# A change to a kernel

A Trainium2 kernel in raw Bass. Each change is traced through the code before it is run; then its result is given, and at the end why.

## The inputs

From the reference program:

~~~python
D_MODEL = 1024
BATCH = 1
SEQ = 1024
DEPTH = 1
DEC_BATCH = 1
DEC_SEQ = 32
PAST_LEN = 256
CHUNK = 64
N_META = 16
A_HEADS = 8
A_KV_HEADS = 2
A_GROUP = A_HEADS // A_KV_HEADS
A_HEAD_DIM = 64
A_Q = A_HEADS * A_HEAD_DIM
A_KV = A_KV_HEADS * A_HEAD_DIM
IDX_HEADS = 8
IDX_DIM = 64
IDX_Q = IDX_HEADS * IDX_DIM
TOPK_MAX = 256
Q_BLOCK = 128
B_HEADS = 4
B_KEY_DIM = 128
B_VAL_DIM = 128
B_KW = B_HEADS * B_KEY_DIM
B_WIDTH = B_HEADS * B_VAL_DIM
REC_BLOCK = 16
D_FF = 2816
ALPHA = (2.0 * DEPTH) ** 0.25
BETA = (8.0 * DEPTH) ** -0.25
LN_EPS = 1e-5
RMS_EPS = 1e-6
NEG_INF = -1e30
IN_SPLIT = (A_Q, A_KV, A_KV, IDX_Q, IDX_DIM, IDX_HEADS, B_KW, B_KW, B_WIDTH, B_WIDTH, D_MODEL, D_MODEL)
IN_TOTAL = A_Q + 2 * A_KV + IDX_Q + IDX_DIM + IDX_HEADS + 2 * B_KW + 2 * B_WIDTH + 2 * D_MODEL
kernel_name = 'hybrid_dsa_hgrn2_streaming_step'
_drawn_inputs = setup_inputs
def setup_inputs(seed: int = 0) -> dict:
    key = jax.random.key(seed)
    ks = iter(jax.random.split(key, 64))
    def nrm(shape, scale=1.0):
        return jax.random.normal(next(ks), shape, jnp.float32) * scale
    din = D_MODEL ** -0.5
    in_scales = (din, din, din * BETA, din, din, din, din, din, din * BETA, din, din, din)
    w_in = jnp.concatenate([nrm((DEPTH, D_MODEL, n), s) for n, s in zip(IN_SPLIT, in_scales)], axis=-1)
    return {
        'x_prompt': nrm((BATCH, SEQ, D_MODEL)),
        'x_sample': nrm((DEC_BATCH, DEC_SEQ, D_MODEL)),
        'cache_k': nrm((DEPTH, DEC_BATCH, PAST_LEN, A_KV_HEADS, A_HEAD_DIM)),
        'cache_v': nrm((DEPTH, DEC_BATCH, PAST_LEN, A_KV_HEADS, A_HEAD_DIM), BETA),
        'cache_kidx': nrm((DEPTH, DEC_BATCH, PAST_LEN, IDX_DIM)),
        'state_hgrn': nrm((DEPTH, DEC_BATCH, B_HEADS, B_KEY_DIM, B_VAL_DIM), 0.5),
        'meta': nrm((N_META, D_MODEL)),
        'ln1_g': 1.0 + nrm((DEPTH, D_MODEL), 0.02),
        'ln1_b': nrm((DEPTH, D_MODEL), 0.02),
        'ffn1_wg': nrm((DEPTH, D_MODEL, D_FF), din),
        'ffn1_wu': nrm((DEPTH, D_MODEL, D_FF), din),
        'ffn1_wd': nrm((DEPTH, D_FF, D_MODEL), (D_FF ** -0.5) * BETA),
        'w_in': w_in,
        'lb_param': nrm((DEPTH + 1, B_KW), 0.1),
        'g_norm': 1.0 + nrm((DEPTH, B_HEADS, B_VAL_DIM), 0.02),
        'w_a_proj': nrm((DEPTH, A_Q, D_MODEL), (A_Q ** -0.5) * BETA),
        'w_b_proj': nrm((DEPTH, B_WIDTH, D_MODEL), (B_WIDTH ** -0.5) * BETA),
        'w_out': nrm((DEPTH, D_MODEL, D_MODEL), din * BETA),
        'ln2_g': 1.0 + nrm((DEPTH, D_MODEL), 0.02),
        'ln2_b': nrm((DEPTH, D_MODEL), 0.02),
        'ffn2_wg': nrm((DEPTH, D_MODEL, D_FF), din),
        'ffn2_wu': nrm((DEPTH, D_MODEL, D_FF), din),
        'ffn2_wd': nrm((DEPTH, D_FF, D_MODEL), (D_FF ** -0.5) * BETA),
        'ln3_g': 1.0 + nrm((DEPTH, D_MODEL), 0.02),
        'ln3_b': nrm((DEPTH, D_MODEL), 0.02),
    }
def setup_inputs(seed=0):
    import zlib
    import numpy as np
    out = dict(_drawn_inputs(seed))
    spreads = {}
    factors = {'cache_k': 5.162,
     'cache_v': 3.524,
     'cache_kidx': 3.097,
     'state_hgrn': 3.796,
     'g_norm': 33.451,
     'ln2_g': 7.743,
     'ln2_b': 16.633,
     'ln3_g': 22.963,
     'ln3_b': 23.809}
    for name, (base, spread) in spreads.items():
        noise = np.random.default_rng([zlib.crc32(name.encode()), seed]).standard_normal(out[name].shape)
        drawn = base * np.exp(spread * noise) if base else spread * noise
        out[name] = __import__('jax').numpy.asarray(drawn.astype(out[name].dtype))
    for name, factor in factors.items():
        out[name] = (out[name] * factor).astype(out[name].dtype)
    return out
~~~

## The kernel

This version passes the check below. Parts that the changes do not touch are left out, as marked.

~~~python
import math
from contextlib import ExitStack
import concourse.bass as bass
from concourse import mybir
F32 = mybir.dt.float32
F32R = mybir.dt.float32r
BF16 = mybir.dt.bfloat16
I32 = mybir.dt.int32
ALU = mybir.AluOpType
ACT = mybir.ActivationFunctionType
AX = mybir.AxisListType
P = 128
D = 1024
KD = D // P
N_META, SEQ, DEC, PAST = 16, 1024, 32, 256
LP = N_META + SEQ
T = LP + DEC
# ... lines 18 to 20 left out
CW = 384
# ... lines 22 to 25 left out
HEADS, DH = 8, 64
# ... lines 27 to 31 left out
BH, DK = 4, 128
# ... lines 33 to 45 left out
def product3(pe, out, w_hi, w_lo, x_hi, x_lo, first, last):
    pe.matmul(out, w_hi, x_hi, start=first, stop=False)
    pe.matmul(out, w_hi, x_lo, start=False, stop=False)
    return pe.matmul(out, w_lo, x_hi, start=False, stop=last)
BASE = 16512
class Core:
    IDENT, Y, H_HI, H_LO = 0, 512, 34816, 69120
    UP_RAW, UP_HI, UP_LO, DN_RAW, DN_HI, DN_LO = 103424, 119808, 136192, 152576, 160768, 168960
    HID_HI, HID_LO, GATE, PROD, NORM, SPARE, END = 177152, 185728, 194304, 197376, 200448, 210304, 212832
# ... lines 55 to 60 stand in the diff
        self.sems.append(self.nc.alloc_semaphore(name=name))
        return self.sems[-1]
# ... lines 63 to 66 left out
    def at(self, offset, name, shape, dtype=F32):
        return self.nc.alloc_sbuf_tensor_at(name, shape, dtype, offset=BASE + offset)
    def ps(self, stack, name, shape):
        return stack.enter_context(self.nc.psum_tensor(name, shape, F32))
# ... lines 71 to 75 left out
        at = self.next
# ... lines 77 to 80 left out
    t0, n = TT[tile]
# ... lines 82 to 90 left out
class Load:
# ... lines 92 to 94 left out
        self.c, self.dram = c, dram
# ... lines 96 to 115 left out
        t0, n = TT[t]
# ... lines 117 to 129 left out
        t0, n = TT[t]
# ... lines 131 to 135 left out
    def rests(self, dve, t):
        dve.wait_ge(self.hi_done, t + 1)
        dve.wait_ge(self.y_done, t + 1)
        dve.tensor_tensor(self.cols(self.c.h_lo, t), self.cols(self.c.y, t), self.cols(self.c.h_hi, t).bitcast(F32),
                          ALU.subtract).then_inc(self.lo_done, 1)
class Norm:
# ... lines 142 to 150 left out
            c.sem(f"{name}_{n}") for n in ("gb", "ones", "mean", "centred", "sq", "var", "sd", "rstd",
                                           "scaled", "shifted", "hi", "lo"))
# ... lines 153 to 157 left out
        t0, w = CHUNKS[n]
        return t[:, k0:k1, t0:t0 + w]
    def bank(self, n):
# ... lines 161 to 194 left out
    def heads(self, act, n):
        for q in range(2):
            act.wait_ge(self.scaled, 2 * n + q + 1)
            for k in range(4 * q, 4 * q + 4):
                y = self.cols(self.c.y, n, k, k + 1)
                act.activation(y, y, ACT.Identity, bias=self.beta[:, k:k + 1],
                               scale=self.gamma[:, k:k + 1]).then_inc(self.shifted, 1)
            act.wait_ge(self.shifted, KD * n + 4 * q + 4)
            act.activation(self.cols(self.c.h_hi, n, 4 * q, 4 * q + 4), self.cols(self.c.y, n, 4 * q, 4 * q + 4),
                           ACT.Copy).then_inc(self.hi_done, 1)
    def constants(self, pool):
        pool.memset(self.ones[:], 1.0 / D).then_inc(self.ones_set, 1)
        pool.memset(self.eps[:], self.eps_value).then_inc(self.ones_set, 1)
    def rests(self, dve, n):
        for q in range(2):
            dve.wait_ge(self.hi_done, 2 * n + q + 1)
            dve.tensor_tensor(self.cols(self.c.h_lo, n, 4 * q, 4 * q + 4), self.cols(self.c.y, n, 4 * q, 4 * q + 4),
                              self.cols(self.c.h_hi, n, 4 * q, 4 * q + 4).bitcast(F32), ALU.subtract).then_inc(self.lo_done, 1)
# ... lines 213 to 228 left out
class Ffn:
# ... lines 230 to 232 left out
    def __init__(self, c, st, dram, name):
# ... lines 234 to 237 left out
        at = lambda o, n, s, d=F32: c.at(o, f"{name}_{n}", s, d)
        sem = lambda n: c.sem(f"{name}_{n}")
        self.up_raw = at(c.UP_RAW, "up_raw", [P, 2, KD, 2 * P])
        self.up_hi = at(c.UP_HI, "up_hi", [P, 2, 2, KD, P], F32R)
        self.up_lo = at(c.UP_LO, "up_lo", [P, 2, 2, KD, P], F32R)
# ... lines 243 to 246 left out
        ps = [c.ps(st, f"{name}_ps{'gu'[m]}{i}", [P, 512]) for i in range(3) for m in range(2)]
# ... lines 248 to 250 left out
        self.up_in, self.dn_in = sem("up_in"), sem("dn_in")
        self.up_hi_done, self.up_lo_done, self.dn_hi_done, self.dn_lo_done = sem("uphi"), sem("uplo"), sem("dnhi"), sem("dnlo")
        self.up_mm, self.dn_mm = sem("up_mm"), sem("dn_mm")
# ... lines 254 to 269 left out
    def split_up(self, act, i, j, used):
        if used == "none":
            act.wait_ge(self.up_first[j], 32)
        else:
            if j == 0:
                act.wait_ge(self.up_in, i * 32)
            act.wait_ge(self.up_mm, 5 if used == "chunk" else i * 6 + (3 * j - 3))
        act.activation(self.up_hi[:, j], self.up_view(j), ACT.Copy).then_inc(self.up_hi_done, 1)
# ... lines 278 to 296 left out
    def rest_up(self, eng, i, j):
        eng.wait_ge(self.up_hi_done, i * 2 + (j + 1))
        eng.tensor_tensor(self.up_lo[:, j], self.up_view(j), self.up_hi[:, j].bitcast(F32), ALU.subtract).then_inc(self.up_lo_done, 1)
# ... lines 300 to 311 left out
    def up_half(self, pe, x, j, n, m, banks=3):
        t0, w = CHUNKS[n]
        ps = (self.ps_gate, self.ps_up)[m][x % banks]
# ... lines 315 to 330 left out
        t0, w = CHUNKS[n]
# ... lines 332 to 356 left out
        t0, w = CHUNKS[n]
# ... lines 358 to 371 left out
        t0, w = CHUNKS[n]
# ... lines 373 to 393 left out
    norm = Norm(c, "ln1", (f.ps_gate[2], f.ps_up[2]), 4.0 * LN_EPS)
# ... lines 395 to 508 left out
class LastNorm:
    PAIR = [2, 2, 2, 0, 1, 2, 0, 1, 2]
# ... lines 511 to 514 left out
        self.c, self.dram, self.name = c, dram, name
# ... lines 516 to 528 left out
         self.bias_done) = (c.sem(f"{name}_{n}") for n in ("gb", "eps", "t1", "stat", "aggr", "sqrt", "recip", "norm", "scaled",
                                                          "shift", "bias"))
# ... lines 531 to 548 left out
        t0, n = TT[t]
# ... lines 550 to 557 left out
    def constants(self, pool):
        pool.memset(self.eps[:], 4.0 * LN_EPS).then_inc(self.eps_set, 1)
# ... lines 560 to 615 left out
class QueryStack:
    def __init__(self, c, name, stack, pairs):
        self.stack, self.pairs = stack, pairs
        self.hi_done, self.lo_done, self.crossed = (c.sem(f"{name}_{n}") for n in ("qhi", "qlo", "qx"))
# ... lines 620 to 624 left out
    def heads(self, act, n, tile):
        for here, _, head, cols, q in self.parts(n, tile):
            act.activation(self.stack[here, head, cols], q, ACT.Copy).then_inc(self.hi_done, 1)
    def rests(self, dve, n, tile):
        for i, (here, _, head, cols, q) in enumerate(self.parts(n, tile)):
            dve.wait_ge(self.hi_done, 4 * n + i + 1)
            dve.tensor_tensor(q, q, self.stack[here, head, cols].bitcast(F32), ALU.subtract).then_inc(self.lo_done, 1)
        for i, (_, there, head, cols, q) in enumerate(self.parts(n, tile)):
            dve.wait_ge(self.lo_done, 4 * n + i + 1)
            dve.tensor_copy(self.stack[there, head, cols], q).then_inc(self.crossed, 1)
def product_stacked(pe, out, queries, k_hi, k_lo):
    pe.matmul(out, queries, k_hi, start=True, stop=False)
    return pe.matmul(out, queries, k_lo, start=False, stop=True)
class Projection:
# ... lines 639 to 647 left out
        self.ps = ps
        self.loaded = [c.sem(f"{name}_loaded{i}") for i in range(2)]
        self.hi_done, self.lo_done, self.mm, self.drained = (
            c.sem(f"{name}_{n}") for n in ("hi_done", "lo_done", "mm", "drained"))
        F = self.FIRST
        order = [(n, i) for i in range(3) for n in range(F)] + [(n, i) for n in range(F, len(tiles)) for i in range(3)]
        self.at = {x: k for k, x in enumerate(order)}
# ... lines 655 to 657 left out
        for col, m, at in self.tiles[n]:
# ... lines 659 to 672 left out
    def multiply(self, pe, n, i):
        t0, w = CHUNKS[i]
        m = self.at[n, i]
        pe.wait_ge(self.lo_done, n + 1)
        if m >= self.banks:
            pe.wait_ge(self.drained, m - self.banks + 1)
        for k in range(KD):
            mm = product3(pe, self.ps[m % self.banks][:, 0:w], self.hi[self.buffer(n)][:, k, :], self.lo[self.buffer(n)][:, k, :],
                          self.c.h_hi[:, k, t0:t0 + w], self.c.h_lo[:, k, t0:t0 + w], k == 0, k == KD - 1)
        mm.then_inc(self.mm, 1)
    def drain(self, act, n, i, outs, func=ACT.Copy, scale=1.0):
        t0, w = CHUNKS[i]
        m = self.at[n, i]
        act.wait_ge(self.mm, m + 1)
        act.activation(outs[:, t0:t0 + w], self.ps[m % self.banks][:, 0:w], func, scale=scale).then_inc(self.drained, 1)
# ... lines 688 to 690 left out
    at, out = 0, {}
# ... lines 692 to 697 left out
SP = {"aq": 0, "ga": 4, "gb": 12, "bg": 20}
# ... lines 699 to 706 stand in the diff
    chunks = [("P", n) for n in range(3 * STEP_TILES)]
# ... lines 708 to 718 left out
class Decay:
# ... lines 720 to 722 left out
        self.c, self.dram = c, dram
# ... lines 724 to 732 left out
        sem = lambda n: c.sem(f"rc_{n}")
# ... lines 734 to 743 left out
    def constants(self, pool):
        keep, causal = self.keep, self.causal
        pool.memset(keep[:], 1.0).then_inc(self.cst, 1)
        pool.memset(causal[:], 1.0).then_inc(self.cst, 1)
        pool.wait_ge(self.cst, 2)
        pool.memset(self.per_block(keep)[:, :, 0:1], 0.0).then_inc(self.cst, 1)
        pool.memset(keep[:, LP:LP + 1], 0.0).then_inc(self.cst, 1)
        pool.affine_select(out=causal[:], in_=causal[:], compare_op=ALU.is_ge, fill=0.0, base=0,
                           pattern=[[1, RB]], channel_multiplier=-1).then_inc(self.cst, 1)
# ... lines 753 to 769 left out
        h, t0 = self.quarters[n % self.NQ]
# ... lines 771 to 781 left out
    def sums(self, dve, h):
        fx, kk, rest, d, g = self.fx, self.kk, self.rest, self.d, self.g
        b_mid, b_end, NRT = self.b_mid, self.b_end, self.NRT
        base = 7 * h
# ... lines 786 to 802 left out
        if h == BH - 1:
            base = 7 * BH
# ... lines 805 to 809 left out
        h, t0 = self.quarters[n % self.NQ]
# ... lines 811 to 813 left out
class Recurrence:
    NRT = NRB + 1
    def __init__(self, c, dram, decay, banks, sb):
        self.c, self.dram = c, dram
# ... lines 818 to 822 left out
        sem = lambda n: c.sem(f"rc_{n}")
# ... lines 824 to 840 left out
        t0, w = self.span(n)
# ... lines 842 to 847 left out
        t0, w = self.span(n)
# ... lines 849 to 853 left out
        t0, w = self.span(n)
# ... lines 855 to 861 left out
        t0, w = self.span(n)
# ... lines 863 to 869 left out
        t0, w = self.span(n)
# ... lines 871 to 886 left out
        t0, w = self.span(n)
# ... lines 888 to 899 left out
        t0, w = self.span(n)
# ... lines 901 to 921 left out
    def keep_out(self, dve, n):
        t0, w = self.span(n)
        dve.wait_ge(self.out_mm, n + 1)
# ... lines 925 to 931 stand in the diff
    NI, NTL = 5, len(tiles)
    FIRST_BI = PROJECTED.index(("bi", 0))
# ... lines 934 to 939 stand in the diff
    banks = [c.ps(st, f"{n}", [P, 512]) for n in ("ixp_ps0", "ixp_ps1", "ixp_ps2", "ixp_ps3", "ix_ps0", "ix_ps1", "ix_ps2", "ix_misc")]
    pr = Projection(c, "ixp", dram["w_in"], tiles, banks[0:4])
    ps_s, ps_misc = banks[4:7], banks[7]
    low = Region(c, 139328, c.DN_RAW)
    scratch, dist = low.take("ix_scratch", [P, 2 * LP]), low.take("ix_dist", [P, LP])
# ... lines 945 to 953 left out
    u, flip, trial, take = (spare.take(f"ix_{n}", [P, NB], I32) for n in ("u", "flip", "trial", "take"))
# ... lines 955 to 961 stand in the diff
    halves = (slice(0, DH), slice(DH, P))
    by_tokens = [(src, dst, TT[t:t + 4], t) for src, dst in ((c.ak, c.k_tok), (c.av, c.v_tok)) for t in range(0, len(TT), 4)]
    ka_hi_done, ka_lo_done, tok_mm, tok_done, tok_out = (sem(n) for n in ("kahi", "kalo", "tok_mm", "tok", "tok_out"))
    queries = QueryStack(c, "ix", c.q_stack, [(2 * j, 2 * j + 1) for j in range(4)])
    k_hi_done, k_lo_done, ks_hi_done, ks_lo_done = (sem(n) for n in ("khi", "klo", "kshi", "kslo"))
    ki_turned, ki_done, ki_out = sem("ki_turned"), sem("ki_done"), sem("ki_out")
    kidx_in, wi_turned, wi_done, kidx_mm, ks_done, k_crossed = (
# ... lines 969 to 976 stand in the diff
        for h in range(HEADS):
# ... lines 978 to 986 stand in the diff
    def scores(b, rows):
        at, keys = SCORE_AT[b]
        return c.score[0:rows, at:at + keys]
    @block.sync
    def _(sp):
        norm.load(sp, dram)
        sp.wait_ge(f.up_lo_done, 2 * GROUPS)
        pr.load(sp, 0)
        pr.load(sp, 1)
        for half in range(2):
            sp.dma_start(kidx_rows[:, :, half * DH:(half + 1) * DH],
# ... lines 998 to 1000 left out
        for n in range(3):
# ... lines 1002 to 1013 stand in the diff
# ... lines 1014 to 1017 left out
    def _(pool):
        pr.split_lo(pool, 0)
# ... lines 1020 to 1027 stand in the diff
            pr.split_lo(pool, n)
    @block.tensor
    def _(pe):
        norm.ready(pe, 0)
        pe.wait_ge(f.prod_done, 6 * GROUPS)
        pr.multiply(pe, 0, 0)
# ... lines 1034 to 1048 left out
        for n in range(2):
            mm = pe.transpose(ps_misc[:, P * (n + 1):P * (n + 2)], kidx_rows[:, n, :], c.ident[:])
        mm.then_inc(kidx_mm, 1)
        pr.wait_drained(pe, NI - 1)
        for b in list(range(1, NB)) + ["s"]:
# ... lines 1054 to 1062 stand in the diff
        pe.wait_ge(k_crossed, 2)
# ... lines 1064 to 1066 left out
        for n, (b, h, k0, w) in enumerate(units):
# ... lines 1068 to 1070 left out
            product_stacked(pe, ps_s[n % 3][:, 0:w], c.q_stack[:, h, at:at + QB], hi[:, k0:k0 + w],
# ... lines 1072 to 1078 stand in the diff
            if what == "P":
                pr.multiply(pe, FIRST_STEP + n // 3, n % 3)
# ... lines 1081 to 1088 left out
    def _(act):
        act.wait_ge(f.up_lo_done, 2 * GROUPS)
# ... lines 1091 to 1094 left out
        act.wait_ge(f.up_mm, 6 * GROUPS)
        pr.split_hi(act, 2)
# ... lines 1097 to 1111 stand in the diff
            if n == 4:
# ... lines 1113 to 1120 stand in the diff
            if kind == "f":
                pr.drain(act, n, i, c.y[:, j, :])
            elif kind in ("ak", "av"):
                pr.drain(act, n, i, c.ak if kind == "ak" else c.av)
            elif kind == "rq":
                pr.drain(act, n, i, c.rq[:, j, :], ACT.Silu)
            elif kind == "bi":
# ... lines 1128 to 1148 stand in the diff
                    pr.drain(act, n, i, out, ACT.Silu if kind == "bg" else ACT.Sigmoid)
                if i == 2:
                    pr.wait_drained(act, n)
# ... lines 1152 to 1157 stand in the diff
            act.wait_ge(s_mm, n + 1)
            if n >= 3:
                act.wait_ge(acc_done, n - 2)
# ... lines 1161 to 1167 stand in the diff
                dc.decay(act, s_mm, len(units))
        for what, n in order:
            if what == "P":
                drain(FIRST_STEP + n // 3, n % 3)
# ... lines 1172 to 1175 left out
            elif what == "K":
                act.wait_ge(dc.scaled, 2 * dc.NQ)
# ... lines 1178 to 1186 stand in the diff
        norm.scale(dve, 1)
        norm.centre(dve, 2)
        norm.rests(dve, 1)
# ... lines 1190 to 1196 stand in the diff
        dve.tensor_copy(ks_t[0:DH, PAST:NS], ik[:, LP:T]).then_inc(ks_done, 1)
        dve.tensor_copy(ks_t[DH:P, PAST:NS], ik[:, LP:T]).then_inc(ks_done, 1)
        dve.wait_ge(k_hi_done, 1)
        dve.tensor_tensor(k_lo[0:DH], ik, k_hi[0:DH].bitcast(F32), ALU.subtract).then_inc(k_lo_done, 1)
        dve.tensor_copy(k_hi[DH:P], k_hi[0:DH]).then_inc(k_crossed, 1)
        dve.wait_ge(k_lo_done, 1)
        dve.tensor_copy(k_lo[DH:P], k_lo[0:DH]).then_inc(k_crossed, 1)
# ... lines 1204 to 1206 left out
        dve.tensor_tensor(ks_lo[:], ks_t[:], ks_hi[:].bitcast(F32), ALU.subtract).then_inc(ks_lo_done, 1)
        dve.wait_ge(wi_turned, 1)
        scale = DH ** -0.5 * HEADS ** -0.5
        turned = ps_s[2][:].rearrange("p (b x) -> p b x", x=DH)
        dve.tensor_scalar(wi[:, 1:NB, :], turned[:, 0:NB - 1, 0:HEADS], scale, None, ALU.mult).then_inc(wi_done, 1)
# ... lines 1212 to 1218 stand in the diff
            m, col = (DEC, NB) if b == "s" else (QB, b)
# ... lines 1220 to 1224 left out
            else:
                dve.wait_ge(acc_done, index[(b, h - 1, k0)] + 1)
# ... lines 1227 to 1235 left out
        done = [0]
# ... lines 1237 to 1273 left out
        base = done[0]
# ... lines 1275 to 1295 left out
        done[0] = base + 31 * per
# ... lines 1297 to 1303 left out
        for n, b, rows in blocks:
# ... lines 1305 to 1317 left out
            settled()
# ... lines 1319 to 1325 stand in the diff
            if what == "e":
                dc.scale_quarter(dve, n)
            elif what == "K":
                for g in range(2):
                    here, there = halves[g], halves[1 - g]
                    dve.wait_ge(ka_hi_done, g + 1)
                    dve.tensor_tensor(c.ka_lo[here, g, :], c.ak[here, 0:LP], c.ka_hi[here, g, :].bitcast(F32),
                                      ALU.subtract).then_inc(ka_lo_done, 1)
# ... lines 1334 to 1348 left out
def pass_order(att_blocks, n_rec):
# ... lines 1350 to 1363 left out
    rec = [("k", 0), ("v", 0), ("u", 0)]
    for m in range(n_rec):
# ... lines 1366 to 1372 stand in the diff
            out.append(rec[done])
            done += 1
        while done == len(rec) and normed < len(norm) * min(1, (i / len(att) - REC_SHARE) / (NORM_SHARE - REC_SHARE)):
            out.append(norm[normed])
            normed += 1
# ... lines 1378 to 1389 left out
def mixers(c, dram):
# ... lines 1391 to 1420 left out
    with ExitStack() as st:
# ... lines 1422 to 1426 left out
        sem = lambda n: c.sem(f"mx_{n}")
# ... lines 1428 to 1433 left out
        qhi_done, qlo_done, crossed, khi_done, klo_done, k_crossed = (
# ... lines 1435 to 1445 left out
        kv_mm, kv_done, s_mm, peak_done, bias_done, exp_done, t_mm, t_done, o_mm, inv_done, otok_done = (
# ... lines 1447 to 1449 left out
        sq, rms = (c.y[:, k:k + 2, :].rearrange("p a t -> p (a t)")[:, 0:3 * CW].rearrange("p (n t) -> p n t", n=3)
                   for k in (4, 6))
        ps_n = [c.ps(st, f"mx_n{i}", [P, 512]) for i in range(3)]
        r = Recurrence(c, dram, c.decay, ps_n, sb)
        gate_in, cst, aq_in = sem("gate"), sem("cst"), [sem(f"aq_in{i}") for i in range(3)]
        sq_done, r_mm, rms_done, rinv_done, on_done, gated, gate_scaled = (
# ... lines 1456 to 1461 stand in the diff
            def _(sp):
                r.load_state(sp)
                for part, spans in enumerate(((0, Q1), (LP, T), (Q1, LP))):
                    for a, z in (spans,):
                        sp.dma_start(c.aq[:, :, a:z], c.spill[SP["aq"]:SP["aq"] + 4, :, a:z].rearrange("n p t -> p n t")).then_inc(aq_in[part], 16)
                    if part == 0:
                        sp.dma_start(ck_tok[:], dram["cache_k"].rearrange("(n p) m -> p n m", p=P)).then_inc(cache_in, 16)
                        sp.dma_start(cv_tok[:, 0:2, :], dram["cache_v"].rearrange("(n p) m -> p n m", p=P)).then_inc(cache_in, 16)
# ... lines 1470 to 1475 stand in the diff
                pool.memset(ones[:], 1.0 / DK).then_inc(cst, 1)
                pool.memset(eps[:], RMS_EPS).then_inc(cst, 1)
                pool.wait_ge(cst, 2)
                normed = 0
                for what, n in order:
                    if what == "Q" and n >= 1:
                        q0, m = blocks[n][0:2]
                        pool.wait_ge(gated, normed)
                        pool.wait_ge(crossed, 2 * n - 2)
                        for g_ in range(2):
# ... lines 1486 to 1488 left out
                            pool.tensor_tensor(q, q, stack[halves[g_], n % 2, 4 * g_:4 * g_ + 4, 0:m].bitcast(F32),
                                               ALU.subtract).then_inc(qlo_done, 1)
                        pool.wait_ge(qlo_done, 2 * n)
                        for g_ in range(2):
                            pool.wait_ge(crossed, 2 * n - 2 + g_)
# ... lines 1494 to 1499 stand in the diff
                        pool.wait_ge(crossed, 2 * stacked)
# ... lines 1501 to 1504 left out
                        normed = n + 1
            @block.tensor
            def _(pe):
                def cache():
                    pe.wait_ge(cache_in, 32)
                    for m, (src, dst, rows) in enumerate(prep):
                        if m >= 2:
                            pe.wait_ge(kv_done, m - 1)
# ... lines 1513 to 1602 left out
            def _(act):
# ... lines 1604 to 1638 left out
                for what, n in act_order(order):
# ... lines 1640 to 1650 left out
                    elif what == "Q":
                        make_stack(n)
                        if n == 1:
                            act.wait_ge(kv_done, len(prep) + 1)
                            for g_ in range(2):
                                act.activation(ks_hi[halves[g_], g_, :], ks_t[halves[g_], :], ACT.Copy).then_inc(khi_done, 1)
# ... lines 1657 to 1660 left out
                    elif what == "X":
                        q0, m = blocks[n][0:2]
                        x = turn_at["X", n]
# ... lines 1664 to 1669 stand in the diff
                            if n >= 1:
# ... lines 1671 to 1673 left out
            def _(dve):
                r.sample_state_grown(dve)
                def stack_rests(b):
                    q0, m = blocks[b][0:2]
                    for g_ in range(2):
                        q = c.aq[halves[g_], :, q0:q0 + m]
                        dve.wait_ge(qhi_done, 2 * b + g_ + 1)
                        dve.tensor_tensor(q, q, stack[halves[g_], b % 2, 4 * g_:4 * g_ + 4, 0:m].bitcast(F32),
                                          ALU.subtract).then_inc(first_qlo_done, 1)
                    for g_ in range(2):
                        dve.wait_ge(first_qlo_done, g_ + 1)
                        dve.tensor_copy(stack[halves[1 - g_], b % 2, 4 * g_:4 * g_ + 4, 0:m],
                                        c.aq[halves[g_], :, q0:q0 + m]).then_inc(first_crossed, 1)
# ... lines 1687 to 1699 left out
                        dve.wait_ge(t_mm, turn_at["T", n - LOOK - 1] + ((keys_tiles(n - LOOK - 1) + 3) // 4))
# ... lines 1701 to 1757 left out
def back(c, block, dram, st):
# ... lines 1759 to 1761 left out
    at = lambda o, n, s, d=F32: c.at(o, f"mo_{n}", s, d)
    sem = lambda n: c.sem(f"mo_{n}")
    outs = (c.aq, c.rq)
    x_hi, x_lo = at(c.H_HI, "x_hi", [P, 2, 4, T], F32R), at(c.H_LO, "x_lo", [P, 2, 4, T], F32R)
    up_raw, dn_raw = at(c.DN_RAW, "up_raw", [P, KD, P]), at(c.DN_RAW + 4096, "dn_raw", [P, KD, P])
    up_hi, up_lo = at(c.UP_LO, "up_hi", [P, 2, KD, P], F32R), at(c.UP_LO + 8192, "up_lo", [P, 2, KD, P], F32R)
    mix_hi, mix_lo = at(c.DN_HI, "mix_hi", [P, 2, 2, CW], F32R), at(c.DN_HI + 6144, "mix_lo", [P, 2, 2, CW], F32R)
# ... lines 1769 to 1775 stand in the diff
    up_in, dn_in = sem("up_in"), sem("dn_in")
    sig_in = [sem(f"sig_in{n}") for n in range(3)]
    y_in = sem("y_in")
    x_hi_done, x_lo_done, up_hi_done, up_lo_done, dn_hi_done, dn_lo_done = (
        sem(n) for n in ("xhi", "xlo", "uphi", "uplo", "dnhi", "dnlo"))
    up_mm, mul_done, sum_done, mhi_done, mix_done, dn_mm, y_done = (
        sem(n) for n in ("up_mm", "mul", "sum", "mhi", "mix", "dn_mm", "y"))
    ln = LastNorm(c, dram, "ln3")
    f = ln.f = Ffn(c, st, dram, "ffn2")
    norm = Norm(c, "ln2", f.ps_dn, LN_EPS)
    L = f.LAST
    PAIRS = KD // 2
    BANKS = [4, 4, 4, 2]
    @block.sync
    def _(sp):
# ... lines 1791 to 1801 stand in the diff
            if t % 2 == 0:
# ... lines 1803 to 1811 left out
            if t == 1:
                sp.dma_start(c.y[:], c.y_spill).then_inc(y_in, 16)
# ... lines 1814 to 1820 stand in the diff
        sp.wait_ge(f.up_lo_done, 2 * GROUPS)
        ln.load(sp)
        ln.stores(sp)
# ... lines 1824 to 1830 stand in the diff
        def split_down(t):
# ... lines 1832 to 1836 left out
            act.activation(dn_hi[:, t % 2], dn_raw[:], ACT.Copy).then_inc(dn_hi_done, 1)
        for n, (t0, w) in enumerate(CHUNKS):
# ... lines 1839 to 1846 stand in the diff
            if t + 2 < KD:
                split_up(t + 2)
                split_up(t + 3)
        norm.squares(act, 0)
        norm.deviation(act, 0)
# ... lines 1852 to 1857 stand in the diff
        norm.squares(act, 2)
        f.silu(act, 0, 0, 0, first=True)
        norm.heads(act, 1)
# ... lines 1861 to 1879 left out
        ln.normalise(act, 1)
        f.silu(act, L, 5, 2, 2)
        ln.deviation(act, 2)
        for s in range(3, ln.NT + 1):
            ln.act_step(act, s)
# ... lines 1885 to 1900 stand in the diff
            rest_down(t + 1)
# ... lines 1902 to 1907 stand in the diff
        f.pool_groups(pool)
        for t in range(ln.NT):
            ln.scale(pool, t)
    @block.tensor
    def _(pe):
        def up(i, x):
# ... lines 1914 to 1928 stand in the diff
            t0, w = CHUNKS[n]
            if n == 0:
                pe.wait_ge(dn_lo_done, 2 * i + 2)
            pe.wait_ge(mix_done, 6 * i + 2 * n + 2)
# ... lines 1933 to 2030 left out
        for n, (t0, w) in enumerate(CHUNKS):
# ... lines 2032 to 2107 left out
def kernel(**inputs):
# ... lines 2109 to 2112 left out
    arrays, dram = {}, {}
    for name, a in inputs.items():
# ... lines 2115 to 2122 left out
        dram[name] = nc.dram_tensor("in_" + name, a.shape, F32, kind="ExternalInput").ap()
    for name, shape, _ in _OUTS:
        dram[name] = nc.dram_tensor("out_" + name, shape, F32, kind="ExternalOutput").ap()
# ... lines 2126 to 2128 left out
~~~

## The check

Each version is built for the chip and then run in the instruction-level simulator with its race detector on. The run must end, and the outputs must be finite and agree with the reference within bounds. A version can fail by a data race, a semaphore race, a deadlock, NaN or inf, wrong values, a read of memory that it has not written, or a refusal by the build. The simulator fills memory that was never written with NaN and refuses most reads of bytes that still belong to an earlier tile. The race detector takes semaphore waits and drains, with what follows from them, as order. Queue order serves between TensorE's matmuls and transposes, except in the row-tile case below; on another engine it does not order a compute instruction's write after an earlier compute instruction's read, whatever the distance. It also counts as data races, when nothing orders them, two engines on one PSUM bank and 32-partition quadrant, reads included; two matmuls from different row tiles of one tiling mode into one bank and quadrant; and two Pool instructions in which different Q7 cores both read or both write the same 16 partitions, the cores being counted from each operand's start partition. A wait on an engine's compute instruction covers its earlier compute instructions. Most reads of SBUF or PSUM bytes last written under another tensor's name are refused, padding included.

## Change 1, to the kernel above

~~~diff
--- before.py
+++ after.py
@@ -55,6 +55,7 @@
     SCORE, KK, RQ, AK, AV, DIST0 = 119808, 160768, 177920, 195072, 199360, 203648
     AQ = SCORE - 4 * 4 * T
     STAGE, V_TOK, SMALL, K_TOK = 139328, 147904, 204224, 205248
+    WA_HI, WA_LO, PAIR = AK, AK + 4096, UP_HI + 3 * 4 * T
     def __init__(self, nc):
         self.nc, self.sems = nc, []
     def sem(self, name):
@@ -699,8 +700,7 @@
 N_SPILLED = 24
 PROJECTED = ([("iq", j) for j in range(4)] + [("ik", 0)] + [("f", j) for j in range(4)] + [("rq", j) for j in range(4)]
              + [("ak", 0), ("av", 0)] + [("aq", j) for j in range(4)] + [("ga", j) for j in range(8)]
-             + [("gb", j) for j in range(3)] + [("bi", j) for j in range(4)] + [("gb", j) for j in range(3, 8)]
-             + [("bg", j) for j in range(4)])
+             + [("gb", j) for j in range(8)] + [("bg", j) for j in range(4)] + [("bi", j) for j in range(4)])
 COLUMN = {"iq": C_IQ, "ik": C_IK, "f": C_BF, "rq": C_BQ, "ak": C_AK, "av": C_AV, "ga": C_GA, "gb": C_GB, "bi": C_BI, "bg": C_BG}
 STEP_TILES = 8
 def tail_order():
@@ -925,7 +925,7 @@
         dve.tensor_copy(self.rq[:, :, t0:t0 + w], self.by_head(self.ps_ao[:, 0:BH * w])).then_inc(self.out_done, 1)
 def index_and_project(c, block, dram, st, f, norm):
     nc = c.nc
-    iq, ik, iw = c.y[:, 0:4, :], c.y[0:DH, 4, :], c.y[DH:P, 4, :]
+    ik, iw = c.y[0:DH, 4, :], c.y[DH:P, 4, :]
     ki_tok = c.y[:, 5, 0:len(TT) * DH].rearrange("p (t d) -> p t d", d=DH)
     tiles = [[(C_AQ + DH * j, DH, 0), (C_AQ + DH * (j + 4), DH, DH)] if kind == "aq" else [(COLUMN[kind] + P * j, P, 0)]
              for kind, j in PROJECTED]
@@ -934,6 +934,7 @@
     c.q_stack = c.at(c.KK, "q_stack", [P, HEADS, QCOLS], F32R)
     c.k_hi, c.k_lo = c.at(c.AK, "k_hi", [P, T], F32R), c.at(c.AV, "k_lo", [P, T], F32R)
     c.aq, c.rq = c.at(c.AQ, "aq", [P, 4, T]), c.at(c.RQ, "rq", [P, 4, T])
+    iq = [c.at(o, f"iq{j}", [P, T]) for j, o in enumerate((c.AK, c.UP_LO, c.UP_LO + 4 * T, c.UP_LO + 8 * T))]
     c.ak, c.av = c.at(c.AK, "ak", [P, T]), c.at(c.AV, "av", [P, T])
     c.score, c.dist0 = c.at(c.SCORE, "score", [P, SCORE_COLS]), c.at(c.DIST0, "dist0", [P, keys_of(0)])
     sem = lambda n: c.sem(f"ix_{n}")
@@ -955,7 +956,6 @@
     bit_i, bit_f = spare.take("ix_bit_i", [P, 1], I32), spare.take("ix_bit_f", [P, 1])
     need = spare.take("ix_need", [P, NB])
     k_hi, k_lo = c.k_hi, c.k_lo
-    stage = c.at(c.STAGE, "ix_stage", [P, 2, T])
     dc = c.decay = Decay(c, dram, spare)
     c.ka_hi, c.ka_lo = c.at(c.Y, "ka_hi", [P, 2, LP], F32R), c.at(c.Y + 8 * LP, "ka_lo", [P, 2, LP], F32R)
     c.k_tok, c.v_tok = c.at(c.K_TOK, "k_tok", [P, len(TT), P]), c.at(c.V_TOK, "v_tok", [P, len(TT), P])
@@ -969,8 +969,7 @@
         sem(n) for n in ("kidx_in", "wi_mm", "wi", "kidx_mm", "ks", "kx"))
     s_mm, relu_done, acc_done = sem("s_mm"), sem("relu"), sem("acc")
     qs_set, dist_set, d = sem("qs"), sem("dist"), sem("d")
-    spilled, late_spilled = [sem(f"spilled{i}") for i in range(3)], [sem(f"late_spilled{i}") for i in range(2)]
-    searched = sem("searched")
+    spilled = [sem(f"spilled{i}") for i in range(3)]
     h_out = [sem(f"h_out{i}") for i in range(3)]
     units = []
     for b in list(range(1, NB)) + ["s"]:
@@ -978,9 +977,9 @@
             units += [(b, h, k0, w) for k0, w in pieces(SCORE_AT[b][1])]
     EARLY = 9
     gap = len(units) // EARLY
-    early = {gap * (j + 1) - 1: (NI + j // 3, j % 3) for j in range(EARLY)}
+    early = {gap * (j + 1) - 1: (NI + 1 + j // 3, j % 3) for j in range(EARLY)}
     index = {x[:3]: n for n, x in enumerate(units)}
-    FIRST_SPILL = [PROJECTED.index(x) for x in (("aq", 0), ("bi", 0), ("gb", 3))]
+    FIRST_SPILL = PROJECTED.index(("aq", 0))
     FIRST_STEP = NTL - STEP_TILES
     order = tail_order()
     blocks = [(n, b, QB) for n, b in enumerate(range(1, NB))] + [(NB - 1, "s", DEC)]
@@ -1002,12 +1001,12 @@
             t0, w = CHUNKS[n]
             sp.wait_ge(norm.shifted, KD * (n + 1))
             sp.dma_start(c.y_spill[:, :, t0:t0 + w], c.y[:, :, t0:t0 + w]).then_inc(h_out[n], 16)
-        for n in range(4, NI + 3):
+        for n in range(4, NI + 4):
             pr.load(sp, n)
         sp.wait_ge(ki_done, len(TT))
         n_out = store_rows(sp, ki_tok, dram["new_kidx_p"], dram["new_kidx_s"], ki_out)
         dc.load_bounds(sp)
-        for n in range(NI + 3, NTL):
+        for n in range(NI + 4, NTL):
             pr.load(sp, n)
         sp.wait_ge(ki_out, n_out)
         sp.wait_ge(tok_done, len(by_tokens))
@@ -1020,8 +1019,10 @@
         pr.split_lo(pool, 1)
         pr.split_lo(pool, 2)
         pr.split_lo(pool, 3)
-        pool.iota(dist[:].bitcast(I32), [[-1, LP]], base=LP - P, channel_multiplier=1).then_inc(dist_set, 1)
         for n in range(4, NTL):
+            if n == NI + 2:
+                pool.wait_ge(queries.crossed, 16)
+                pool.iota(dist[:].bitcast(I32), [[-1, LP]], base=LP - P, channel_multiplier=1).then_inc(dist_set, 1)
             if n == NI + 6:
                 pool.wait_ge(s_mm, len(units))
                 dc.constants(pool)
@@ -1054,9 +1055,11 @@
             t0, m, col = (LP, DEC, NB - 1) if b == "s" else (N_META + QB * b, QB, b - 1)
             mm = pe.transpose(ps_s[2][0:m, col * DH:(col + 1) * DH], iw[:, t0:t0 + m], c.ident[DH:P, DH:P])
         mm.then_inc(wi_turned, 1)
+        for i in range(3):
+            pr.multiply(pe, NI, i)
         pe.wait_ge(ks_done, 3)
         for t, (t0, n) in enumerate(TT):
-            mm = pe.transpose((pr.ps[3] if t < 8 else ps_misc)[0:n, t % 8 * DH:(t % 8 + 1) * DH], ik[0:DH, t0:t0 + n],
+            mm = pe.transpose((pr.ps[2] if t < 8 else ps_misc)[0:n, t % 8 * DH:(t % 8 + 1) * DH], ik[0:DH, t0:t0 + n],
                               c.ident[0:DH, 0:DH])
         mm.then_inc(ki_turned, 1)
         pe.wait_ge(queries.crossed, 16)
@@ -1072,7 +1075,7 @@
                             lo[:, k0:k0 + w]).then_inc(s_mm, 1)
             if n in early:
                 pr.multiply(pe, *early[n])
-        for n in range(NI + EARLY // 3, FIRST_STEP):
+        for n in range(NI + 1 + EARLY // 3, FIRST_STEP):
             for i in range(3):
                 pr.multiply(pe, n, i)
         for what, n in order:
@@ -1097,15 +1100,18 @@
         pr.split_hi(act, 3)
         norm.heads(act, 1)
         norm.squares(act, 2)
+        for n in range(3):
+            pr.drain(act, n, 0, iq[n])
         norm.deviation(act, 2)
+        pr.drain(act, 3, 0, iq[3])
         norm.heads(act, 2)
-        for i in range(3):
-            act.wait_ge(h_out[i], 16)
+        for i in (1, 2):
             for n in range(4):
-                pr.drain(act, n, i, iq[:, n, :])
+                pr.drain(act, n, i, iq[n])
         for n in range(NI):
             if n >= 4:
                 for i in range(3):
+                    act.wait_ge(h_out[i], 16)
                     pr.drain(act, n, i, c.y[:, 4, :])
             if n < 2:
                 pr.split_hi(act, n + 4)
@@ -1113,8 +1119,9 @@
                 pr.split_hi(act, n + 2)
             pr.wait_drained(act, n)
             if n < 4:
-                queries.heads(act, n, iq[:, n, :])
+                queries.heads(act, n, iq[n])
             else:
+                act.wait_ge(queries.crossed, 4)
                 act.activation(k_hi[0:DH], ik, ACT.Copy).then_inc(k_hi_done, 1)
         def drain(n, i):
             kind, j = PROJECTED[n]
@@ -1128,21 +1135,17 @@
                 if i == 0:
                     x = (j - 1) % 3
                     if j >= 1:
-                        act.wait_ge(spilled[x], 16 * len(range(x, FIRST_SPILL[1] - FIRST_SPILL[0], 3)))
+                        act.wait_ge(spilled[x], 16 * len(range(x, N_SPILLED, 3)))
                 pr.drain(act, n, i, c.y[:, 4 + j, :])
             else:
-                late = n >= FIRST_SPILL[2]
-                m = n - FIRST_SPILL[2 if late else 0]
-                out = stage[:, m % 2, :] if late else c.y[:, 5 + m % 3, :]
-                sent = late_spilled[m % 2] if late else spilled[m % 3]
+                m = n - FIRST_SPILL
+                out, sent = c.y[:, 5 + m % 3, :], spilled[m % 3]
                 if i == 0:
-                    if late and m == 0:
-                        act.wait_ge(searched, 1)
-                    if not late and m == 0:
+                    if m == 0:
                         act.wait_ge(ki_out, 48)
                         act.wait_ge(qs_set, 8)
-                    if m >= (2 if late else 3):
-                        act.wait_ge(sent, 16 * (m // (2 if late else 3)))
+                    if m >= 3:
+                        act.wait_ge(sent, 16 * (m // 3))
                 if kind == "aq":
                     pr.drain(act, n, i, out, scale=qscale[:, j:j + 1])
                 else:
@@ -1152,6 +1155,8 @@
                     act.dma_start(c.spill[SP[kind] + j], out).then_inc(sent, 16)
             if i == 2 and n + 2 < NTL:
                 pr.split_hi(act, n + 2)
+        for i in range(3):
+            drain(NI, i)
         act.wait_ge(queries.crossed, 16)
         for n, (b, h, k0, w) in enumerate(units):
             m = DEC if b == "s" else QB
@@ -1161,7 +1166,7 @@
             act.activation(relu[0:m, n % 3, 0:w], ps_s[n % 3][0:m, 0:w], ACT.Relu).then_inc(relu_done, 1)
             if n in early:
                 drain(*early[n])
-        for n in range(NI + EARLY // 3, FIRST_STEP):
+        for n in range(NI + 1 + EARLY // 3, FIRST_STEP):
             for i in range(3):
                 drain(n, i)
             if n == NI + 5:
@@ -1178,9 +1183,7 @@
                 for g in range(2):
                     act.activation(c.ka_hi[halves[g], g, :], c.ak[halves[g], 0:LP], ACT.Copy).then_inc(ka_hi_done, 1)
         for i in range(3):
-            act.wait_ge(spilled[i], 16 * len(range(i, FIRST_SPILL[1] - FIRST_SPILL[0], 3)))
-        for i in range(2):
-            act.wait_ge(late_spilled[i], 16 * len(range(i, NTL - FIRST_SPILL[2], 2)))
+            act.wait_ge(spilled[i], 16 * len(range(i, N_SPILLED, 3)))
     @block.vector
     def _(dve):
         norm.rests(dve, 0)
@@ -1190,7 +1193,7 @@
         norm.scale(dve, 2)
         norm.rests(dve, 2)
         for n in range(4):
-            queries.rests(dve, n, iq[:, n, :])
+            queries.rests(dve, n, iq[n])
         dve.wait_ge(kidx_mm, 1)
         dve.tensor_copy(ks_t[:, 0:PAST], ps_misc[:, P:3 * P]).then_inc(ks_done, 1)
         pr.wait_drained(dve, NI - 1)
@@ -1212,7 +1215,7 @@
         dve.tensor_scalar(wi[0:DEC, NB, :], turned[0:DEC, NB - 1, 0:HEADS], scale, None, ALU.mult).then_inc(wi_done, 1)
         dve.wait_ge(ki_turned, 1)
         for t, (t0, n) in enumerate(TT):
-            bank = pr.ps[3] if t < 8 else ps_misc
+            bank = pr.ps[2] if t < 8 else ps_misc
             dve.tensor_copy(ki_tok[0:n, t, :], bank[0:n, t % 8 * DH:(t % 8 + 1) * DH]).then_inc(ki_done, 1)
         dve.wait_ge(wi_done, 2)
         for n, (b, h, k0, w) in enumerate(units):
@@ -1319,7 +1322,6 @@
             step(dve.scalar_tensor_tensor(out=s, in0=r_, scalar=FAR, in1=dist[0:rows, z0:z0 + keys],
                                           op0=ALU.mult, op1=ALU.add))
             settled()
-        dve.memset(bit_f[:], 0.0).then_inc(searched, 1)
         for h in range(BH):
             dc.sums(dve, h)
         for what, n in order:
@@ -1366,7 +1368,7 @@
         rec += [("k", m + 1), ("a", m), ("v", m + 1), ("o", m), ("u", m + 1)] if m + 1 < n_rec else [("a", m), ("o", m)]
     ahead = 8
     norm = [x for h in range(BH) for x in [("q", h), ("n", h)] + [("r", 3 * h + i) for i in range(3)]]
-    out, done, normed = [("Q", 0)] + rec[0:ahead] + [("c", 0)], ahead, 0
+    out, done, normed = rec[0:5] + [("Q", 0)] + rec[5:ahead] + [("c", 0)], ahead, 0
     for i, part in enumerate(att):
         out.append(part)
         while done < len(rec) and done - ahead < (len(rec) - ahead) * (i + 1) / (REC_SHARE * len(att)):
@@ -1456,6 +1458,9 @@
             sem(n) for n in ("sq", "r_mm", "rms", "rinv", "on", "gated", "gate_scaled"))
         prep = [(c.av[:, LP:T], cv_tok[0:DEC, 2, :], DEC)]
         prep += [(ck_tok[:, n, :], ks_t[:, n * P:(n + 1) * P], P) for n in range(2)]
+        c.wa_hi, c.wa_lo = c.at(c.WA_HI, "wa_hi", [P, KD, P], F32R), c.at(c.WA_LO, "wa_lo", [P, KD, P], F32R)
+        wa_raw = c.at(c.K_TOK, "wa_raw", [P, KD, P])
+        wa_in, wa_hi_done, wa_lo_done = sem("wa_in"), sem("wa_hi"), sem("wa_lo")
         Q1 = N_META + 2 * QB
         with nc.Block() as block:
             @block.sync
@@ -1470,6 +1475,8 @@
                 sp.dma_start(gn[:], dram["g_norm"].rearrange("h v -> v h"), allow_slow_non_contiguous=True).then_inc(gate_in, 16)
                 for h in range(BH):
                     sp.dma_start(gate[h][:], c.spill[SP["bg"] + h]).then_inc(gate_in, 16)
+                for k, name in ((0, "w_a_proj"), (4, "w_b_proj")):
+                    sp.dma_start(wa_raw[:, k:k + 4, :], dram[name].rearrange("(k p) m -> p k m", p=P)[:, :, 0:P]).then_inc(wa_in, 16)
                 r.store_states(sp)
             @block.gpsimd
             def _(pool):
@@ -1494,6 +1501,11 @@
                             pool.tensor_copy(stack[halves[1 - g_], n % 2, 4 * g_:4 * g_ + 4, 0:m],
                                              c.aq[halves[g_], :, q0:q0 + m]).then_inc(crossed, 1)
                         stacked = n
+                        if n == 5:
+                            pool.wait_ge(crossed, 2 * n)
+                            pool.wait_ge(wa_hi_done, 1)
+                            pool.tensor_tensor(c.wa_lo[:], wa_raw[:], c.wa_hi[:].bitcast(F32), ALU.subtract).then_inc(wa_lo_done, 1)
+                            pool.wait_ge(wa_lo_done, 1)
                     elif what == "q":
                         if n == 0:
                             pool.wait_ge(gate_in, 16 * (1 + BH))
@@ -1664,6 +1676,10 @@
                         act.wait_ge(t_mm, x + 1)
                         act.activation(c.aq[:, :, q0:q0 + m], ps_t[x % 2][:].rearrange("p (j q) -> p j q", j=4)[:, :, 0:m],
                                        ACT.Copy).then_inc(t_done, 1)
+                        if n == 3:
+                            act.wait_ge(kv_done, len(prep) + 1)
+                            act.wait_ge(wa_in, 32)
+                            act.activation(c.wa_hi[:], wa_raw[:], ACT.Copy).then_inc(wa_hi_done, 1)
                     elif what == "n":
                         for i, (t0, w) in enumerate(CHUNKS):
                             act.wait_ge(r_mm, 3 * n + i + 1)
@@ -1769,7 +1785,7 @@
     dn_hi, dn_lo = at(177920, "dn_hi", [P, 2, KD, P], F32R), at(177920 + 8192, "dn_lo", [P, 2, KD, P], F32R)
     sig = [[at(o, f"sig{t}{g}", [P, T]) for g, o in enumerate(os)]
            for t, os in enumerate(((c.UP_HI, c.UP_HI + 4288), (c.UP_HI + 8576, c.DN_HI + 12288)))]
-    pa, pb = at(c.GATE, "pa", [P, CW]), at(c.GATE + 1536, "pb", [P, CW])
+    pa, pb = at(c.PAIR, "pa", [P, CW]), at(c.PAIR + 1536, "pb", [P, CW])
     with ExitStack() as own:
         ps = [[c.ps(own, f"mo_ps{n}{i}", [P, 512]) for i in range(2)] for n in "ab"]
         ps_dn = [c.ps(own, f"mo_psd{i}", [P, 512]) for i in range(4)]
@@ -1791,11 +1807,14 @@
         def load_sig(t, n, j, g):
             t0, w = CHUNKS[n]
             sp.dma_start(sig[j][g][:, t0:t0 + w], c.spill[(SP["ga"], SP["gb"])[g] + t + j][:, t0:t0 + w]).then_inc(sig_in[n], 16)
-        for t in range(KD):
-            if t >= 1:
-                sp.wait_ge(up_lo_done, t)
+        def load_up(t):
             for src, k in ((wa, 0), (wb, 4)):
                 sp.dma_start(up_raw[:, k:k + 4, :], src[:, :, t * P:(t + 1) * P]).then_inc(up_in, 16)
+        load_up(1)
+        for t in range(KD):
+            if t >= 2:
+                sp.wait_ge(up_lo_done, t - 1)
+                load_up(t)
             if t >= 1:
                 sp.wait_ge(dn_lo_done, t)
             sp.dma_start(dn_raw[:], wo[:, t, :].rearrange("p (n m) -> p n m", m=P)).then_inc(dn_in, 16)
@@ -1814,7 +1833,7 @@
                 norm.load(sp, dram)
                 for j in range(2):
                     f.load_up_first(sp, j)
-        sp.wait_ge(up_lo_done, KD)
+        sp.wait_ge(up_lo_done, KD - 1)
         sp.wait_ge(dn_lo_done, KD)
         f.load_down_first(sp)
         f.loads(sp)
@@ -1824,7 +1843,7 @@
     @block.scalar
     def _(act):
         def split_up(t):
-            act.wait_ge(up_in, 32 * (t + 1))
+            act.wait_ge(up_in, 32 * t)
             if t >= 2:
                 act.wait_ge(up_mm, 6 * (t // 2) - 1 + t % 2)
             act.activation(up_hi[:, t % 2], up_raw[:], ACT.Copy).then_inc(up_hi_done, 1)
@@ -1839,8 +1858,7 @@
             for g in range(2):
                 act.activation(x_hi[:, g, :, t0:t0 + w], outs[g][:, :, t0:t0 + w], ACT.Copy).then_inc(x_hi_done, 1)
             if n == 0:
-                split_up(0)
-        split_up(1)
+                split_up(1)
         for t in range(0, KD, 2):
             split_down(t)
             split_down(t + 1)
@@ -1852,6 +1870,7 @@
         norm.heads(act, 0)
         act.wait_ge(mul_done, 6 * KD)
         f.split_up(act, 0, 0, "none")
+        act.wait_ge(mix_done, 6 * PAIRS)
         f.split_up(act, 0, 1, "none")
         norm.squares(act, 1)
         norm.deviation(act, 1)
@@ -1885,16 +1904,13 @@
     @block.gpsimd
     def _(pool):
         def rest_up(t):
-            pool.wait_ge(up_hi_done, t + 1)
+            pool.wait_ge(up_hi_done, t)
             pool.tensor_tensor(up_lo[:, t % 2], up_raw[:], up_hi[:, t % 2].bitcast(F32),
                                ALU.subtract).then_inc(up_lo_done, 1)
         def rest_down(t):
             pool.wait_ge(dn_hi_done, t + 1)
             pool.tensor_tensor(dn_lo[:, t % 2], dn_raw[:], dn_hi[:, t % 2].bitcast(F32),
                                ALU.subtract).then_inc(dn_lo_done, 1)
-        norm.constants(pool)
-        ln.constants(pool)
-        rest_up(0)
         rest_up(1)
         for t in range(0, KD, 2):
             rest_down(t)
@@ -1902,6 +1918,10 @@
             if t + 2 < KD:
                 rest_up(t + 2)
                 rest_up(t + 3)
+            if t == 0:
+                pool.wait_ge(up_mm, 5)
+                norm.constants(pool)
+                ln.constants(pool)
         pool.wait_ge(up_mm, 3 * KD)
         f.rest_up(pool, 0, 0)
         f.rest_up(pool, 0, 1)
@@ -1914,15 +1934,16 @@
             n, j = x // 2, x % 2
             t0, w = CHUNKS[n]
             at = 6 * i + x
-            if x < 2:
-                pe.wait_ge(up_lo_done, 2 * i + j + 1)
+            if x < 2 and (i or j):
+                pe.wait_ge(up_lo_done, 2 * i + j)
+            w_hi, w_lo = (up_hi[:, j], up_lo[:, j]) if i or j else (c.wa_hi, c.wa_lo)
             for g in range(2):
                 if i == 0 and j == 0:
                     pe.wait_ge(x_lo_done, 2 * n + g + 1)
                 if at >= 2:
                     pe.wait_ge(mul_done, 2 * at + g - 3)
                 for q in range(4):
-                    mm = product3(pe, ps[g][x % 2][:, 0:w], up_hi[:, j, 4 * g + q, :], up_lo[:, j, 4 * g + q, :],
+                    mm = product3(pe, ps[g][x % 2][:, 0:w], w_hi[:, 4 * g + q, :], w_lo[:, 4 * g + q, :],
                                   x_hi[:, g, q, t0:t0 + w], x_lo[:, g, q, t0:t0 + w], q == 0, q == 3)
             mm.then_inc(up_mm, 1)
         def down(i, n):
~~~

### Trace

1. The hunks, in diff order.
 - Constants: `WA_HI`=195072, `WA_LO`=199168, `PAIR`=119808+12864=132672.
 - `PROJECTED`: all gb, then bg, with bi last.
 - `iq` leaves `c.y` for AK, UP_LO, UP_LO+4288 and UP_LO+8576. `stage`, `late_spilled` and `searched` go.
 - `early` shifts by one tile; one `FIRST_SPILL`; loads split at NI+4.
 - The `dist` iota moves to pool n=7.
 - PE multiplies tile 5 before the ki transposes, which use `pr.ps[2]` instead of `ps[3]`.
 - ACT drains iq early, waits `h_out` only for tile 4, and waits `crossed` 4 before `k_hi`. Tile 5 drains before the scores.
 - DVE hunks follow the same names; `searched` is removed.
 - `pass_order` puts five recurrence parts before Q0.
 - mixers: `wa_raw`, `wa_hi`, `wa_lo` with DMA, ACT split and Pool rest.
 - back: `pa`/`pb` at PAIR, tile 0 of up taken from `c.wa_*`, counts shifted by one, constants later, an added `mix_done` wait.

2. Do the iq buffers overwrite live data? iq0 is 195072..199360, over the FFN gate and prod buffers. ACT drains it after `norm.squares(act, 2)`, which needs the chunk 2 mean. That needs every down product, and so every reader of prod. iq1..3 are 136192..149056, over FFN `up_lo`; those products ended before the projection (`f.prod_done` at 6*GROUPS). Closed, apart from the projection buffers, whose addresses are left out.

3. Who next writes those bytes? `k_hi` is at AK. `act.wait_ge(queries.crossed, 4)` covers all four pieces of n=0, and the DVE copies are the last readers. Score is 119808..139328 and overlaps iq1. Its first DVE write follows a relu, which follows s_mm, which follows `crossed` 16. `dist` starts at 139328+8320=147648 and overlaps iq3; the iota now follows `pool.wait_ge(queries.crossed, 16)`. Scratch is written by ACT's relus, which follow `act.wait_ge(queries.crossed, 16)`, and then by the later search. Closed.

4. Can the iota's place on Pool deadlock? It holds back split_lo(7) only. `crossed` 16 needs tiles 0..3. PE's inserted multiply(5) needs split_lo(5), issued earlier. split_hi(6) comes at n=4 in the ACT loop, and split_hi(7) at drain(5,2). Load(8) precedes SP's `ki_done` wait. No cycle.

5. Banks: tile 4 has m=12,13,14 and tile 5 has m=15,16,17, on banks 3,0,1. The ki transposes use bank 2, last held by m=14, which `pr.wait_drained(pe, NI - 1)` covers. Tile 6 starts at m=18, bank 2, in the first early slot. By then PE has waited for relus, the relus for `acc_done`, and that wait covers the earlier DVE ki copies. m=16 and m=17 wait for drained 13 and 14. Closed.

6. The y tiles: tile 4 goes to y[4] after `h_out[0..2]`. Its first product follows all chunk 2 products, hence all `h_lo` reads of y. Tile 5 (f0) goes to y[0], free after the same waits. ki_tok in y[5] follows the tile 4 drains. Closed.

7. Spills: aq 4, ga 8, gb 8, bg 4 make 24; each of three semaphores reaches 128. bi1..3 wait for 128 on x=0,1,2, the owners of y[5..7]. bi0 uses y[4], whose ik and iw readers are done. The last stage tiles formerly waited for `searched`; they now use y only. Early tiles are 6,7,8 and the sweep starts at 9 (rq0), after every score read of q_stack. NI+5=10 is still in the sweep. Counts agree.

8. mixers: `wa_raw` is 205248..209344, over k_tok, in a new block. `wa_hi` ends at 199168 and `wa_lo` at 203264. av[LP:T] starts at 203520, outside. ak[LP:T] starts at 199232, inside `wa_lo`. The wait `kv_done` at len(prep)+1=4 precedes `wa_hi`, the same count that ks_hi uses for the completed ks_t, and Pool's rest follows `wa_hi_done`. Other mixers tensors there are left out.

9. Can Pool's wait at Q5 lock? Crossed 10 is issued before it, so block 5 can proceed. ACT raises `wa_hi_done` at X3. A lock would need ACT or PE to need stack 6 before X3. The attention order and LOOK are left out, so no cycle can be shown. Moving Q0 changes one shared list; its three earliest companions still keep their relative order.

10. back counts: load_up(1) raises `up_in` to 32, and split_up(1) waits 32. For t=2 SP waits `up_lo_done` 1, split_up waits 64 and rest_up waits 2. For i=1, j=0 PE waits 2; for t=7 everything is 7, and SP's final wait is KD-1=7. For i=0, j=0 PE reads `c.wa_hi`/`c.wa_lo` under their writing names, with the block end between. Good.

11. PAIR ends at 135744, below UP_LO 136192, and starts where sig[1][0] ends. FFN `up_hi[:, 1]` is 128000..136192 and overlaps it; `act.wait_ge(mix_done, 6 * PAIRS)`=24 covers the last pa/pb use. `up_hi[:, 0]` ends at 128000 and meets only sig, under `mul_done` 48. Closed.

12. NORM starts at 200448, inside `wa_lo`. Pool's constants now wait for `up_mm` 5, meaning x=0..4 of i=0, and x=4 is the last j=0 use. Closed for them. Does `norm.load(sp, dram)` at t=1 write gamma and beta there? SP shows only `dn_lo_done` 1 before it, which does not show `up_mm` 5. If they lie in 200448..203264 this is a race. Norm's offsets and nine lines of SP's loop are left out, so the overlap cannot be established.

13. Weighing: no printed line gives a failure. The main open risk is a data race at `norm.load`, then a lock at Pool's Q5. The riskiest newly placed writes that can be checked are the constants over `wa_lo`, closed by `pool.wait_ge(up_mm, 5)`. The forecast is a pass, with a race as the likeliest alternative.

Verdict before the run: it passes the check (chance of passing: 62 in 100).

### Result

The version passed the check. It also gave the right result on a Trainium2 chip.

## Why change 1 passed

A near version failed with a data race:

~~~text
RaceCondition: Single-core race (core 0)
WRITE(ffn2_up_hi_12408) without proper synchronization with prior op READ(mo_pa_12395) which is DVE instruction #1909, but this WRITE is only synchronized with DVE instructions through #1906.
Prior Instruction I-16497 : DVE TensorTensor wait:S[mo_mhi]>=24 out=[dt.float32r@mo_mix_lo_12388_set+384:[[1536, 128], [1, 304]]] in=[dt.float32@mo_pa_12395_set:[[384, 128], [1, 304]], dt.float32@mo_mix_hi_12387_set+384:[[1536, 128], [1, 304]]] op=AluOpType.subtract  update:S[mo_mix]++1
[cut]
~~~

From that version to this one:

~~~diff
--- before.py
+++ after.py
@@ -1871,4 +1871,5 @@
         act.wait_ge(mul_done, 6 * KD)
         f.split_up(act, 0, 0, "none")
+        act.wait_ge(mix_done, 6 * PAIRS)
         f.split_up(act, 0, 1, "none")
         norm.squares(act, 1)
~~~

The easiest break is the new home of `pa` and `pb`. `PAIR` is 132672, so `pa` takes 132672 to 134208 and `pb` 134208 to 135744. The FFN's `up_hi` starts at `UP_HI`, with 8192 bytes per half, so `f.split_up(act, 0, 1, "none")` writes 128000 to 136192, over both.

The last reader of `pa` is the DVE subtraction that raises `mix_done`. `act.wait_ge(mul_done, 6 * KD)` asks only for the 48 multiplications, and the sum and subtraction come after them. The near version had only that wait. Its message names the pair: a write of `ffn2_up_hi` against DVE #1909 reading `mo_pa`, with DVE covered only through #1906. The reader waited for `mo_mhi` 24 and then raised `mo_mix`.

Here `act.wait_ge(mix_done, 6 * PAIRS)` asks for 24, the increment of the last such subtraction. By the check's rule, a wait on an engine's compute instruction covers its earlier compute instructions, so every use of `pa` and `pb` is ordered. The rule that the semaphore wait supplies the order comes from the check; the missing order comes from the message.

The half-0 split ends at 128000, below `PAIR`, so it may stand before the new wait. The chip gave the right result for this version; the near version on a chip is not run.

The trace in hindsight. Step 11 decided it: the overlap of 128000 to 136192 with `pa` and `pb`, and the count of 24, recompute correctly, and the near version's message confirms the need for the wait.

Step 4 is false in "holds back split_lo(7) only": the iota stands ahead of every later Pool split too, though tiles 4 to 6 are issued before it, so its conclusion stands. Step 10 is false in "for t=7 everything is 7": PE and `rest_up` wait for 7, but SP's load waits for 6 and `split_up` for 224.

Steps 9 and 12 rested on left-out lines. The pass shows no deadlock at Pool's Q5 and no race reported at `norm.load`; it does not print the offsets or the order that make it so. Steps 3, 5 and 8 also lean partly on unprinted lines.

To carry over. When scratch moves under a buffer that a later phase writes, compute both byte ranges and check that the writer waits for the scratch's last reader, here the subtraction after the sums, and not for an earlier stage such as the multiplications.
